# A change to a kernel

A Trainium2 kernel in Tile for eight cores. Each change is traced through the code before it is run; then its result is given, and at the end why.

## The inputs

From the reference program:

~~~python
D_MODEL = 1024
BATCH = 1
SEQ = 1024
DEPTH = 1
CHUNK = 64
HEAD_DIM = 64
A_HEADS = 4
A_LEFT_CHUNKS = 8
A_MAX_REL = 128
B_HEADS = 4
C_HEADS = 4
IDX_HEADS = 4
IDX_DIM = 64
TOPK_MAX = 256
N_BRANCH = 3
MIX_W = 256
D_FF = 2816
CONV_W = 3
Q_BLOCK = 128
ROPE_THETA = 10000.0
EPS = 1e-6
NEG = -1e30
COL_SIZES = (MIX_W, MIX_W, MIX_W,
             MIX_W, MIX_W, MIX_W, B_HEADS,
             MIX_W, HEAD_DIM, HEAD_DIM,
             IDX_HEADS * IDX_DIM, IDX_DIM, IDX_HEADS,
             N_BRANCH * D_MODEL)
N_IN = sum(COL_SIZES)
kernel_name = "hybrid_streaming_encoder"
_drawn_inputs = setup_float32
def setup_float32(seed: int = 0) -> dict:
    key = jax.random.key(0)
    ks = jax.random.split(key, 16)
    f32 = jnp.float32
    nrm = lambda k, shape, s: jax.random.normal(k, shape, f32) * s
    return {
        'x': nrm(ks[0], (BATCH, SEQ, D_MODEL), 1.0),
        'c': nrm(ks[1], (BATCH, D_MODEL), 1.0),
        'w_ada': nrm(ks[2], (DEPTH, D_MODEL, 6 * D_MODEL), D_MODEL ** -0.5),
        'b_ada': nrm(ks[3], (DEPTH, 6 * D_MODEL), 0.01),
        'norm_g': 1.0 + nrm(ks[4], (DEPTH, 4, D_MODEL), 0.05),
        'w_in': nrm(ks[5], (DEPTH, D_MODEL, N_IN), D_MODEL ** -0.5),
        'b_gate': nrm(ks[6], (DEPTH, N_BRANCH, D_MODEL), 0.01),
        'rel_table': nrm(ks[7], (DEPTH, A_HEADS, 2 * A_MAX_REL + 1), 0.2),
        'b_forget': jax.random.uniform(ks[8], (DEPTH, B_HEADS), f32, 1.0, 4.0),
        'w_branch': nrm(ks[9], (DEPTH, N_BRANCH, MIX_W, D_MODEL), MIX_W ** -0.5),
        'w_out': nrm(ks[10], (DEPTH, D_MODEL, D_MODEL), D_MODEL ** -0.5),
        'w_up': nrm(ks[11], (DEPTH, D_MODEL, 2 * D_FF), D_MODEL ** -0.5),
        'conv_w': nrm(ks[12], (DEPTH, CONV_W, D_FF), CONV_W ** -0.5),
        'conv_b': nrm(ks[13], (DEPTH, D_FF), 0.01),
        'w_down': nrm(ks[14], (DEPTH, D_FF, D_MODEL), D_FF ** -0.5),
    }
def setup_float32(seed=0):
    import zlib
    import numpy as np
    out = dict(_drawn_inputs(seed))
    spreads = {}
    factors = {'b_ada': 2.851, 'b_gate': 28.165, 'rel_table': 4.098, 'conv_b': 8.0}
    for name, (base, spread) in spreads.items():
        noise = np.random.default_rng([zlib.crc32(name.encode()), seed]).standard_normal(out[name].shape)
        drawn = base * np.exp(spread * noise) if base else spread * noise
        out[name] = __import__('jax').numpy.asarray(drawn.astype(out[name].dtype))
    for name, factor in factors.items():
        out[name] = (out[name] * factor).astype(out[name].dtype)
    return out
def setup_inputs():
    return {k: jnp.asarray(v).astype(jnp.bfloat16) for k, v in setup_float32(0).items()}
~~~

## The kernel

This version passes the check below.

~~~python
import numpy as np
import ml_dtypes
from concourse import mybir
import concourse.bass as bass
BF = mybir.dt.bfloat16
F16 = mybir.dt.float16
F32 = mybir.dt.float32
AL = mybir.AluOpType
AF = mybir.ActivationFunctionType
AX = mybir.AxisListType
G8 = [list(range(8))]
NEG = -1e30
NIT = 13
def input_shard_spec():
    return {}
def _consts():
    bf = ml_dtypes.bfloat16
    ident = np.eye(128, dtype=np.float32)
    anti = ident[::-1].copy()
    cb = np.concatenate([ident, anti, np.ones((128, 128), np.float32)], 1).astype(bf)
    tri = np.triu(np.ones((128, 128), np.float32))
    cf = np.concatenate([tri - 1.0, np.ones((128, 128), np.float32)], 1).astype(np.float32)
    q = np.arange(128)[:, None]
    bm = np.zeros((2, 128, 2, 1024), np.float32)
    for dl in range(8):
        k = np.arange(128)[None]
        a = np.zeros((128, 128), np.float32)
        if dl == 0:
            a[(q < 64) & (k >= 64)] = NEG
        if dl == 4:
            a[(q >= 64) & (k < 64)] = NEG
        if dl > 4:
            a[:] = NEG
        b = np.zeros((128, 128), np.float32)
        if dl == 0:
            b[k > q] = NEG
        for w, m in ((0, a), (1, b)):
            bm[w, :, 0, (7 - dl) * 128:(8 - dl) * 128] = m
            bm[w, :, 1, dl * 128:(dl + 1) * 128] = m.T
    pos = np.arange(1024, dtype=np.float32)
    inv = (10000.0 ** (-np.arange(0, 64, 2, dtype=np.float32) / 64)).astype(np.float32)
    ang = np.tile((pos[:, None] * inv[None]).T, (4, 1))
    rot = np.zeros((128, 128), np.float32)
    for h in range(2):
        for i in range(32):
            rot[h * 64 + 32 + i, h * 64 + i] = -1.0
            rot[h * 64 + i, h * 64 + 32 + i] = 1.0
    cso = np.stack([np.concatenate([np.cos(ang)[:, c * 128:c * 128 + 128], np.sin(ang)[:, c * 128:c * 128 + 128], rot], 1) for c in range(8)]).astype(np.float16)
    fl = np.zeros((8, 128, 16), np.float32)
    adm = np.zeros((8, 128, 1024), np.float32)
    for c in range(8):
        fl[c, :, 0] = float(c < 4)
        fl[c, :, 1] = float(c >= 4)
        if c >= 4:
            fl[c, :, 4 + c - 4] = -1.0
        if c > 0:
            fl[c, :, 8 + c - 1] = 1.0
        adm[c] = np.where((np.arange(1024) // 64)[None] > ((c * 128 + np.arange(128)) // 64)[:, None], NEG, 0.0)
    return cb, cf, bm.reshape(2, 128, 2048).astype(bf), cso, fl, adm.astype(bf)
def kernel(tc, ins, outs):
    nc = tc.nc
    cb_n, cf_n, bm_n, cso_n, fl_n, adm_n = _consts()
    cb_d = nc.inline_tensor(cb_n, name="c_bf")
    cf_d = nc.inline_tensor(cf_n, name="c_f")
    bm_d = nc.inline_tensor(bm_n, name="c_bm")
    cso_d = nc.inline_tensor(cso_n, name="c_cso")
    fl_d = nc.inline_tensor(fl_n, name="c_fl")
    adm_d = nc.inline_tensor(adm_n, name="c_adm")
    dscr = nc.dram_tensor("d_scr", [512], BF)
    pid = nc.sync.partition_id()
    isb = pid // 4
    colh = pid * 64 + isb * 512
    x_d = ins["x"][0]
    win = ins["w_in"][0].rearrange("(k p) n -> p k n", p=128)
    wad = ins["w_ada"][0].rearrange("(k p) n -> p k n", p=128)
    wup = ins["w_up"][0].rearrange("(k p) n -> p k n", p=128)
    wdn = ins["w_down"][0].rearrange("(k p) n -> p k n", p=128)
    wbr = ins["w_branch"][0].rearrange("b (k p) n -> p (b k) n", p=128)
    wou = ins["w_out"][0].rearrange("(k p) n -> p k n", p=128)
    def pool(fn, **kw):
        cm = fn(**kw)
        return cm, cm.__enter__()
    cP, P = pool(tc.sbuf_pool, name="per", bufs=1)
    cZ, ZP = pool(tc.sbuf_pool, name="zone", bufs=1)
    TAGS = {"mT": "a2k", "x1b": "a2k", "yo0": "ysb0", "yo1": "ysb1", "gT": "tg", "hm": "tz", "F": "tz2", "yc": "tz2"}
    def T(shape, dt, name):
        return P.tile(shape, dt, name=name, tag=TAGS.get(name, name))
    def Z(kb, shape, dt, name):
        return ZP.tile(shape, dt, name=name, tag=name, offset=int(kb * 1024))
    cPS, PS = pool(tc.psum_pool, name="psb", bufs=2)
    cPB, PB = pool(tc.psum_pool, name="pss", bufs=4)
    def big(dt=F32, n=1024):
        return PS.tile([128, n], dt, name="big")
    def sml(dt=F32, n=512):
        return PB.tile([128, n], dt, name="sml")
    mm = nc.tensor.matmul
    V = nc.vector
    S = nc.scalar
    g = nc.gpsimd
    SYNC = mybir.DependencyInfo(mybir.DependencyClass.Sync, mybir.DependencyReason.DATA)
    issued = []
    hold = []
    def ld(out, src, nbytes, win_=1 << 20):
        d = nc.sync.dma_start(out=out, in_=src)
        acc = 0
        for i_, b_ in reversed(issued):
            acc += b_
            if acc >= win_:
                tc.add_manual_dep(d.ins, i_.name, SYNC, reason="pace")
                break
        if hold:
            tc.add_manual_dep(d.ins, hold.pop().ins.name, SYNC, reason="pace")
        issued.append((d.ins, nbytes))
        return d
    cMS = tc.manual_schedule()
    cMS.__enter__()
    MB = 1 << 20
    cb = T([128, 384], BF, "cb")
    P1 = T([88, 128], BF, "P1")
    ld(P1[32:40, :], ins["c"][0].rearrange("(k p) -> k p", p=128), 2048)
    ld(P1[0:32, :], ins["norm_g"][0].rearrange("a (k p) -> (a k) p", p=128), 8192)
    ld(P1[40:88, :], ins["b_ada"][0].rearrange("(k p) -> k p", p=128), 12288)
    ld(cb[:], cb_d[:, :], 98304)
    ident = cb[:, 0:128]
    anti = cb[:, 128:256]
    onesb = cb[:, 256:384]
    wa1 = Z(32, [128, 8, 256], BF, "wa1")
    ld(wa1[:], wad[:, :, bass.ds(pid * 256, 256)], MB // 2)
    xo = T([128, 1024], BF, "xo")
    ld(xo[:], x_d[bass.ds(pid * 128, 128), :], MB // 4)
    relr = T([1, 257], BF, "relr")
    ld(relr[:], ins["rel_table"][0][bass.ds(pid % 4, 1), :], 514)
    cso = Z(141, [128, 384], F16, "cso")
    wC = Z(44, [128, 8, 712], BF, "wC")
    ld(cso[:], cso_d[bass.ds(pid, 1), :, :].rearrange("a p f -> (a p) f"), 98304, 700000)
    for k in range(0, 4, 2):
        ld(wC[:, k:k + 2, :], win[:, k:k + 2, 1536:2248], 364544, 1500000)
    qcT = T([128, 4, 128], BF, "qcT")
    qiT = T([64, 4, 128], BF, "qiT")
    kvo = T([128, 256], BF, "kvo")
    kvall = Z(88, [128, 8, 256], BF, "kvall")
    kcT = kvall[64:128, :, 0:128]
    kiT = kvall[0:64, :, 0:128]
    lfo = T([128, 8], BF, "lfo")
    lfall = T([128, 8, 8], BF, "lfall")
    lq = T([128, 8], F32, "lq")
    fb32 = T([128, 4], F32, "fb32")
    zk = Z(8, [128, 128], F16, "zk")
    tk1 = Z(9, [128, 128], F16, "tk1")
    tk2 = Z(10, [128, 128], F16, "tk2")
    wi = T([128, 4], F32, "wi")
    zq = Z(11, [128, 512], F16, "zq")
    dw = T([128, 4, 128], BF, "dw")
    tq1 = Z(12, [128, 512], F16, "tq1")
    tq2 = Z(13, [128, 512], F16, "tq2")
    qTa = Z(60, [128, 1024], BF, "qTa")
    kTa = Z(62, [128, 1024], BF, "kTa")
    vh = T([128, 8, 65], BF, "vh")
    drow = T([1, 256], BF, "drow")
    d32 = T([1, 2], F32, "d32")
    drz = T([1, 256], BF, "drz")
    F = T([128, 256], BF, "F")
    V.memset(drz[:], 0.0)
    V.memset(kvo[:, 192:256], 1.0)
    pw2 = T([128, NIT + 2], F32, "pw2")
    for i in range(NIT + 2):
        g.memset(pw2[:, i:i + 1], 2.0 ** -i)
    g.memset(qTa[64:96, :], 0.0)
    g.memset(qTa[96:128, :], 1.0)
    g.memset(kTa[64:128, :], 0.0)
    g.memset(kTa[64:65, :], 1.0)
    g.memset(vh[:, :, 64:65], 1.0)
    mhalf = T([128, 8], F32, "mhalf")
    V.memset(mhalf[:], -0.5)
    dum = T([128, 2], F32, "dum")
    S.activation(out=dum[:, 0:1], in_=mhalf[:, 0:1], func=AF.Tanh)
    P1T = T([128, 88], F32, "P1T")
    p = sml(BF, 1024)
    nc.tensor.transpose(p[:, 0:88], P1[:], ident[0:88, 0:88])
    V.tensor_copy(out=P1T[:], in_=p[:, 0:88])
    ngT, cT, baT = P1T[:, 0:32], P1T[:, 32:40], P1T[:, 40:88]
    cth = T([128, 8], F32, "cth")
    S.activation(out=cth[:], in_=cT, func=AF.Tanh, scale=0.5)
    cact = T([128, 8], BF, "cact")
    ch = T([128, 8], F32, "ch")
    V.tensor_scalar(out=ch[:], in0=cT, scalar1=0.5, scalar2=None, op0=AL.mult)
    V.scalar_tensor_tensor(out=cact[:], in0=cth[:], scalar=1.0, in1=ch[:], op0=AL.add, op1=AL.mult)
    m1 = T([128, 2], F32, "m1")
    p = sml()
    for i in range(7):
        mm(p[:, 0:384], lhsT=ident, rhs=cb[:], start=i == 0, stop=i == 6)
    p = sml()
    for f in range(2):
        for k in range(8):
            mm(p[:, f:f + 1], lhsT=wa1[:, k, f * 128:f * 128 + 128], rhs=cact[:, k:k + 1], start=k == 0, stop=k == 7)
    V.tensor_copy(out=m1[:], in_=p[:, 0:2])
    p = sml()
    for i in range(14):
        mm(p[:, 0:256], lhsT=wa1[:, i % 8, 0:128], rhs=wa1[:, i % 8, :], start=i == 0, stop=i == 13)
    def gather(dst, srcap, pat="R p f -> S p R f", kind="repeat"):
        with tc.collective(replica_groups=G8, shared_outs=[dst], sems=1) as cc:
            (rv,) = cc.sems
            n = cc.remote_dma_broadcast_einops(dst, srcap, remote_sem=rv, **{kind: pat})
            cc.wait_inc(rv, n, acquire=[dst])
    def rstd(out, src, n):
        V.tensor_scalar(out=out, in0=src, scalar1=1.0 / 1024, scalar2=1e-6, op0=AL.mult, op1=AL.add)
        g.tensor_tensor(out=out, in0=out, in1=mhalf[:, 0:n], op=AL.pow)
    M1 = T([128, 8, 2], F32, "M1")
    a1 = T([128, 8], F32, "a1")
    b1 = T([128, 8], F32, "b1")
    jq = T([128, 1024], BF, "jq")
    s0 = T([128, 2], F32, "s0")
    xn = Z(0, [128, 1024], BF, "xn")
    with tc.collective(replica_groups=G8, shared_outs=[M1[:]], sems=1) as cc:
        n_ = cc.remote_dma_broadcast_einops(M1[:], m1[:], remote_sem=cc.sems[0], repeat="R p f -> S p R f")
        hold.append(S.activation(out=jq[:], in_=xo[:], func=AF.Square, accum_out=s0[:, 0:1]))
        for k in range(4, 8, 2):
            ld(wC[:, k:k + 2, :], win[:, k:k + 2, 1536:2248], 364544, 1500000)
        rotm = cso[:, 256:384]
        bfo = T([128, 4], BF, "bfo")
        ld(bfo[:], ins["b_forget"][0:1, :].to_broadcast([128, 4]), 1024)
        bg3 = T([3, 128], BF, "bg3")
        ld(bg3[:], ins["b_gate"][0].flatten()[bass.ds(pid * 384, 384)].rearrange("(a f) -> a f", a=3), 768)
        P2 = T([88, 128], BF, "P2")
        fl = T([128, 16], F32, "fl")
        ld(fl[:], fl_d[bass.ds(pid, 1), :, :].rearrange("a p f -> (a p) f"), 8192)
        rstd(s0[:, 1:2], s0[:, 0:1], 1)
        V.tensor_scalar(out=xn[:], in0=xo[:], scalar1=s0[:, 1:2], scalar2=None, op0=AL.mult)
        cc.wait_inc(cc.sems[0], n_, acquire=[M1[:]])
    M1f = M1[:].rearrange("p r f -> p (r f)")
    V.tensor_tensor(out=b1[:], in0=M1f[:, 0:8], in1=baT[:, 0:8], op=AL.add)
    V.tensor_tensor(out=a1[:], in0=M1f[:, 8:16], in1=baT[:, 8:16], op=AL.add)
    V.scalar_tensor_tensor(out=a1[:], in0=a1[:], scalar=1.0, in1=ngT[:, 0:8], op0=AL.add, op1=AL.mult)
    hTo = T([128, 8, 128], BF, "hTo")
    hTh = [Z(16, [128, 8, 512], BF, "hTh0"), Z(24, [128, 8, 512], BF, "hTh1")]
    for q4 in range(4):
        p = sml(BF, 1024)
        for e in range(2):
            k = q4 * 2 + e
            nc.tensor.transpose(p[:, e * 128:e * 128 + 128], xn[:, k * 128:k * 128 + 128], ident)
        for e in range(2):
            k = q4 * 2 + e
            if q4 % 2 == 0:
                S.activation(out=hTo[:, k, :], in_=p[:, e * 128:e * 128 + 128], func=AF.Identity, scale=a1[:, k:k + 1], bias=b1[:, k:k + 1])
            else:
                V.tensor_scalar(out=hTo[:, k, :], in0=p[:, e * 128:e * 128 + 128], scalar1=a1[:, k:k + 1], scalar2=b1[:, k:k + 1], op0=AL.mult, op1=AL.add)
    def qrope(w):
        ws_ = slice(w * 256, w * 256 + 256)
        V.tensor_tensor(out=v2(tq1[:, ws_]), in0=v2(zq[:, ws_]), in1=b2_(cso[:, 0:128]), op=AL.mult)
        p = sml()
        mm(p[:, 0:256], lhsT=rotm, rhs=zq[:, ws_], start=True, stop=True)
        V.tensor_tensor(out=v2(tq2[:, ws_]), in0=v2(p[:, 0:256]), in1=b2_(cso[:, 128:256]), op=AL.mult)
        dst = (qiT, qcT)[w]
        for hf in range(2):
            dv = dst[w * 64:w * 64 + 64].rearrange("p (g e) s -> p g e s", e=2)[:, :, hf, :]
            sl = slice(hf * 64, hf * 64 + 64)
            V.tensor_tensor(out=dv, in0=v2(tq1[sl, ws_]), in1=v2(tq2[sl, ws_]), op=AL.add)
    b2_ = lambda a: a.rearrange("p (g s) -> p g s", g=1).to_broadcast([128, 2, 128])
    v2 = lambda a: a.rearrange("p (g s) -> p g s", g=2)
    with tc.collective(replica_groups=G8, shared_outs=[hTh[0][:], hTh[1][:], kvall[:], lfall[:]], sems=4) as cc:
        def hsend(hf):
            return cc.remote_dma_broadcast_einops(hTh[hf][:], hTo[:, hf * 4:hf * 4 + 4, :].rearrange("p k s -> p (k s)"), remote_sem=cc.sems[hf], repeat="R p f -> S p R f")
        ns = [hsend(0)]
        p = sml()
        pk_ = p[:, 0:128]
        p2_ = sml()
        for k in range(8):
            mm(pk_[0:64, :], lhsT=wC[:, k, 644:708], rhs=hTo[:, k, :], start=k == 0, stop=k == 7, tile_position=(0, 0))
        for k in range(8):
            mm(pk_[64:128, :], lhsT=wC[:, k, 260:324], rhs=hTo[:, k, :], start=k == 0, stop=k == 7, tile_position=(0, 64))
        for k in range(8):
            mm(p2_[:, 0:64], lhsT=hTo[:, k, :], rhs=wC[:, k, 324:388], start=k == 0, stop=k == 7)
        for c0 in (0, 708):
            o_ = 64 if c0 == 0 else 68
            for k in range(8):
                mm(p2_[:, o_:o_ + 4], lhsT=hTo[:, k, :], rhs=wC[:, k, c0:c0 + 4], start=k == 0, stop=k == 7)
        S.activation(out=zk[:], in_=pk_, func=AF.Copy)
        p = sml()
        mm(p[:, 0:128], lhsT=rotm, rhs=zk[:], start=True, stop=True)
        V.tensor_tensor(out=tk1[:], in0=zk[:], in1=cso[:, 0:128], op=AL.mult)
        S.activation(out=kvo[:, 128:192], in_=p2_[:, 0:64], func=AF.Copy)
        S.activation(out=wi[:], in_=p2_[:, 68:72], func=AF.Copy, scale=1.0 / 32)
        V.tensor_tensor(out=tk2[:], in0=p[:, 0:128], in1=cso[:, 128:256], op=AL.mult)
        kadd = V.tensor_tensor(out=kvo[:, 0:128], in0=tk1[:], in1=tk2[:], op=AL.add)
        V.tensor_tensor(out=fb32[:], in0=p2_[:, 64:68], in1=bfo[:], op=AL.add)
        nkv = cc.remote_dma_broadcast_einops(kvall[:], kvo[:], remote_sem=cc.sems[2], repeat="R p f -> S p R f")
        ns.append(hsend(1))
        V.tensor_copy(out=d32[:, 0:1], in_=relr[:, 256:257])
        V.tensor_scalar(out=drow[:, 0:256], in0=relr[:, 1:257], scalar1=d32[:, 0:1], scalar2=None, op0=AL.subtract)
        def qproj(w):
            p = sml()
            for gi, c0 in (((0, 388), (1, 516)) if w == 0 else ((0, 4), (1, 132))):
                for k in range(8):
                    mm(p[:, gi * 128:gi * 128 + 128], lhsT=wC[:, k, c0:c0 + 128], rhs=hTo[:, k, :], start=k == 0, stop=k == 7)
            S.activation(out=zq[:, w * 256:w * 256 + 256], in_=p[:, 0:256], func=AF.Copy, scale=1.0 if w == 0 else 0.125)
        qproj(0)
        S.activation(out=lq[:, 0:4], in_=fb32[:], func=AF.Abs)
        S.activation(out=lq[:, 0:4], in_=lq[:, 0:4], func=AF.Exp, scale=-1.0)
        S.activation(out=lq[:, 0:4], in_=lq[:, 0:4], func=AF.Ln, bias=1.0)
        qrope(0)
        for h in range(4):
            V.tensor_scalar(out=dw[:, h, :], in0=ident, scalar1=wi[:, h:h + 1], scalar2=None, op0=AL.mult)
        V.scalar_tensor_tensor(out=lq[:, 4:8], in0=fb32[:], scalar=0.0, in1=lq[:, 0:4], op0=AL.min, op1=AL.subtract)
        V.tensor_copy(out=lfo[:, 0:4], in_=lq[:, 4:8])
        V.tensor_tensor(out=lfo[:, 4:8], in0=lq[:, 4:8], in1=lfo[:, 0:4], op=AL.subtract)
        qproj(1)
        p = sml()
        for i in range(4):
            mm(p[:], lhsT=hTo[:, i % 8, :], rhs=wC[:, i % 8, 4:516], start=i == 0, stop=i == 3)
        cc.wait_inc(cc.sems[2], nkv, acquire=[kvall[:]])
        nlf = cc.remote_dma_broadcast_einops(lfall[:], lfo[:], remote_sem=cc.sems[3], repeat="R p f -> S p R f")
        for hf in range(2):
            cc.wait_inc(cc.sems[hf], ns[hf], acquire=[hTh[hf][:]])
        cc.wait_inc(cc.sems[3], nlf, acquire=[lfall[:]])
    hold.append(kadd)
    adm = T([128, 1024], BF, "adm")
    ld(adm[:], adm_d[bass.ds(pid, 1), :, :].rearrange("a p f -> (a p) f"), MB // 4)
    wgl = Z(98, [128, 8, 384], BF, "wgl")
    for k in range(0, 8, 4):
        ld(wgl[:, k:k + 4, :], win[:, k:k + 4, bass.ds(pid * 384 + 2248, 384)], 393216)
    cf = T([128, 256], F32, "cf")
    ld(cf[:], cf_d[:, :], 131072)
    tri, onesf = cf[:, 0:128], cf[:, 128:256]
    wqk = Z(142, [128, 8, 128], BF, "wqk")
    ld(wqk[:, :, 0:64], win[:, :, bass.ds(colh, 64)], MB // 4)
    ld(wqk[:, :, 64:128], win[:, :, bass.ds(colh + 256, 64)], MB // 4)
    ld(dscr[256:512].rearrange("(a f) -> a f", a=1), drz[:], 0)
    ld(dscr[0:256].rearrange("(a f) -> a f", a=1), drow[:], 0)
    ld(F[:], bass.AP(tensor=dscr, offset=0, ap=[[1, 128], [1, 256]]), 65536)
    bm = Z(56, [128, 2048], BF, "bm")
    ld(bm[:], bm_d[bass.ds(isb, 1), :, :].rearrange("a p f -> (a p) f"), MB // 2)
    ws = Z(144, [128, 8, 64], BF, "ws")
    ld(ws[:], win[:, :, bass.ds(colh + 512, 64)], MB // 4)
    ld(P2[0:22, :], ins["conv_b"][0].rearrange("(k p) -> k p", p=128), 5632)
    ld(P2[22:88, :], ins["conv_w"][0].rearrange("a (k p) -> (a k) p", p=128), 16896)
    wa2 = Z(36, [128, 8, 512], BF, "wa2")
    for k in range(0, 8, 4):
        ld(wa2[:, k:k + 4, :], wad[:, k:k + 4, bass.ds(pid * 512 + 2048, 512)], MB // 2)
    hv = [t_[:].rearrange("p r (k s) -> p r k s", k=4) for t_ in hTh]
    def hT(k, r0, nr):
        return hv[k // 4][:, r0:r0 + nr, k % 4, :]
    def vproj(t):
        p = sml()
        for e in range(4):
            for k in range(8):
                mm(p[:, e * 64:e * 64 + 64], lhsT=hT(k, t + e, 1)[:, 0, :], rhs=ws[:, k, :], start=k == 0, stop=k == 7)
        S.activation(out=vh[:, t:t + 4, 0:64], in_=p[:, 0:256].rearrange("p (e f) -> p e f", e=4), func=AF.Copy)
    rl = Z(0, [128, 4, 1024], BF, "rl")
    def idx(hp, n):
        if n == 0:
            p = big()
            pv = p[:].rearrange("p (e f) -> p e f", e=2)
            ps = [pv[:, 0, :], pv[:, 1, :]]
        else:
            ps = [sml()[:], sml()[:]]
        for e in range(2):
            mm(ps[e], lhsT=qiT[:, hp * 2 + e, :], rhs=kiT[:, n * 4:n * 4 + 4, :], start=True, stop=True)
        o = rl[:, hp * 2:hp * 2 + 2, n * 512:n * 512 + 512]
        for o_, i_ in ([(o, pv)] if n == 0 else [(o[:, 0, :], ps[0]), (o[:, 1, :], ps[1])]):
            if hp == 0:
                S.activation(out=o_, in_=i_, func=AF.Relu)
            else:
                V.tensor_scalar(out=o_, in0=i_, scalar1=0.0, scalar2=None, op0=AL.max)
    idx(0, 0)
    idx(1, 0)
    idx(0, 1)
    idx(1, 1)
    qrope(1)
    st = T([128, 4], F32, "st")
    mb = T([128, 2], BF, "mb")
    sc = Z(77, [128, 1024], BF, "sc")
    ck = Z(79, [128, 1024], BF, "ck")
    gt = Z(81, [128, 1024], BF, "gt")
    eq = Z(83, [128, 1024], BF, "eq")
    ms = Z(85, [128, 1024], BF, "ms")
    W = T([128, NIT + 2], F32, "W")
    f1 = T([128, 8, 4], F32, "f1")
    lf = T([128, 8], F32, "lf")
    pf = T([128, 8], F32, "pf")
    def forget1():
        g.tensor_tensor(out=f1[:], in0=lfall[:, :, 0:4], in1=lfall[:, :, 4:8], op=AL.add)
        g.tensor_tensor(out=f1[:], in0=f1[:], in1=fl[:, 4:8].rearrange("p (a f) -> p a f", a=1).to_broadcast([128, 8, 4]), op=AL.mult)
        g.tensor_tensor(out=f1[:, :, 0:2], in0=f1[:, :, 0:2], in1=f1[:, :, 2:4], op=AL.add)
        g.tensor_tensor(out=lf[:], in0=f1[:, :, 0], in1=f1[:, :, 1], op=AL.add)
    def forget2a():
        V.tensor_tensor_scan(out=pf[:], data0=onesb[:, 0:1].to_broadcast([128, 8]), data1=lf[:], initial=0.0, op0=AL.mult, op1=AL.add)
    forget1()
    for n in range(2):
        sl = slice(n * 512, n * 512 + 512)
        p = sml()
        for h in range(4):
            mm(p[:], lhsT=dw[:, h, :], rhs=rl[:, h, sl], start=h == 0, stop=h == 3)
        S.activation(out=ck[:, sl], in_=p[:], func=AF.Copy)
        V.tensor_reduce(out=st[:, n:n + 1], in_=ck[:, sl], axis=AX.X, op=AL.max, apply_absolute_value=True)
        if n == 0:
            V.tensor_tensor(out=sc[:, sl], in0=ck[:, sl], in1=adm[:, sl], op=AL.add)
    V.tensor_tensor(out=st[:, 2:3], in0=st[:, 0:1], in1=st[:, 1:2], op=AL.max)
    V.tensor_scalar(out=mb[:, 0:1], in0=st[:, 2:3], scalar1=1.02, scalar2=1e-30, op0=AL.mult, op1=AL.add)
    V.tensor_tensor(out=W[:], in0=pw2, in1=mb[:, 0:1].to_broadcast([128, NIT + 2]), op=AL.mult)
    V.tensor_tensor(out=sc[:, sl], in0=ck[:, sl], in1=adm[:, sl], op=AL.add)
    BM, BMT = bm[:, 0:1024], bm[:, 1024:2048]
    tz = T([128, 256], BF, "tz")
    tz2 = T([128, 256], BF, "tz2")
    bff = T([128, 4], F32, "bff")
    fo = T([128, 8], F32, "fo")
    fa = T([128, 8], F32, "fa")
    ncum = T([128, 8], F32, "ncum")
    c3 = T([128, 3, 8], BF, "c3")
    maxf = T([128, 8], F32, "maxf")
    negm = T([128, 8], BF, "negm")
    abs_ = [Z(o_, [128, 1024], BF, "abs%d" % i_) for i_, o_ in enumerate((73, 75, 50, 52))]
    jab = Z(48, [128, 1024], BF, "jab")
    tg8 = T([128, 8, 384], BF, "tg")
    tg = tg8[:].rearrange("p r (f s) -> p (r f) s", f=3)
    tgl = Z(92, [128, 8, 384], BF, "tgl")
    bgT = T([128, 3], F32, "bgT")
    def qkproj(n):
        p = sml()
        for k in range(8):
            mm(p[:], lhsT=wqk[:, k, :], rhs=hT(k, n * 4, 4), start=k == 0, stop=k == 7)
        S.activation(out=qTa[0:64, n * 512:n * 512 + 512], in_=p[0:64, :], func=AF.Copy, scale=0.125)
        S.activation(out=kTa[0:64, n * 512:n * 512 + 512], in_=p[64:128, :], func=AF.Copy)
    def forget2():
        p = sml()
        mm(p[:, 0:8], lhsT=tri, rhs=lf[:], start=True, stop=False)
        mm(p[:, 0:8], lhsT=onesf, rhs=pf[:], start=False, stop=True)
        S.activation(out=ncum[:], in_=p[:, 0:8], func=AF.Copy)
        for c in range(3):
            g.tensor_copy(out=c3[:, c, :], in_=ncum[:])
            if c < 2:
                g.tensor_tensor(out=ncum[:], in0=ncum[:], in1=c3[:, c, :], op=AL.subtract)
    def forget3():
        for n in range(2):
            p = sml()
            for t in range(4):
                mm(p[96:99, t * 128:t * 128 + 128], lhsT=c3[:, :, n * 4 + t], rhs=ident, start=True, stop=True, tile_position=(0, 96))
            S.activation(out=kTa[96:99, n * 512:n * 512 + 512], in_=p[96:99, :], func=AF.Copy)
    def bias1():
        p = sml()
        mm(p[:, 0:256], lhsT=anti, rhs=F[:], start=True, stop=True)
        S.activation(out=tz[:], in_=p[:, 0:256], func=AF.Copy, scale=fl[:, 0:1])
        g.tensor_tensor(out=BMT[:, 0:256], in0=BMT[:, 0:256], in1=tz[:], op=AL.add)
    def bias2():
        p = sml(BF, 1024)
        for dl in range(2):
            nc.tensor.transpose(p[:, (1 - dl) * 128:(2 - dl) * 128], tz[:, dl * 128:dl * 128 + 128], ident)
        S.activation(out=tz2[:], in_=p[:, 0:256], func=AF.Copy)
        g.tensor_tensor(out=BM[:, 768:1024], in0=BM[:, 768:1024], in1=tz2[:], op=AL.add)
    def pass1(i):
        w = (i + 1) * 128
        p = big()
        o = (7 - i) * 128
        for n in range(0, w, 512):
            e = min(w, n + 512)
            bs = [(a0, a1) for a0, a1 in ((n, min(e, (i - 3) * 128)), (max(n, (i - 1) * 128), e)) if a1 > a0]
            mm(p[:, n:e], lhsT=qTa[:, i * 128:i * 128 + 128], rhs=kTa[:, n:e], start=True, stop=not bs)
            for q_, (a0, a1) in enumerate(bs):
                mm(p[:, a0:a1], lhsT=ident, rhs=BM[:, o + a0:o + a1], start=False, stop=q_ == len(bs) - 1)
        S.activation(out=abs_[i % 4][:, 0:w], in_=p[:, 0:w], func=AF.Copy)
    def pmax(i):
        w = (i + 1) * 128
        V.tensor_scalar(out=jab[:, 0:w], in0=abs_[i % 4][:, 0:w], scalar1=1.0, scalar2=None, op0=AL.mult, op1=AL.max, accum_out=maxf[:, i:i + 1])
    def negrow(n):
        sl = slice(n * 4, n * 4 + 4)
        V.tensor_scalar(out=negm[:, sl], in0=maxf[:, sl], scalar1=-1.0, scalar2=None, op0=AL.mult)
        p = sml()
        for i in range(4):
            mm(p[64:65, i * 128:i * 128 + 128], lhsT=negm[:, n * 4 + i:n * 4 + i + 1], rhs=ident, start=True, stop=True, tile_position=(0, 64))
        S.activation(out=qTa[64:65, n * 512:n * 512 + 512], in_=p[64:65, :], func=AF.Copy)
    PT = {}
    PTO = [64 * 1024]
    def pass2(j):
        w = (8 - j) * 128
        p = big()
        for n in range(0, w, 512):
            e = min(w, n + 512)
            bs = [(a0, a1) for a0, a1 in ((n, min(e, 256)), (max(n, 512), e)) if a1 > a0]
            mm(p[:, n:e], lhsT=kTa[:, j * 128:j * 128 + 128], rhs=qTa[:, j * 128 + n:j * 128 + e], start=True, stop=not bs)
            for q_, (a0, a1) in enumerate(bs):
                mm(p[:, a0:a1], lhsT=ident, rhs=BMT[:, a0:a1], start=False, stop=q_ == len(bs) - 1)
        pt = Z(PTO[0] / 1024, [128, w], BF, "PT%d" % j)
        PTO[0] += w * 2
        S.activation(out=pt[:], in_=p[:, 0:w], func=AF.Exp)
        PT[j] = pt
    def gates(fc, ns_=(0, 1), eng=g):
        for n in ns_:
            p = sml()
            for k in range(8):
                mm(p[:], lhsT=wgl[:, k, fc * 128:fc * 128 + 128], rhs=hT(k, n * 4, 4), start=k == 0, stop=k == 7)
            tv = tgl[:, n * 4:n * 4 + 4, fc * 128:fc * 128 + 128]
            S.activation(out=tv, in_=p[:].rearrange("p (s f) -> p s f", s=4), func=AF.Tanh, scale=0.5, bias=bgT[:, fc:fc + 1])
            if eng is None:
                continue
            eng.tensor_scalar(out=tv, in0=tv, scalar1=1.0, scalar2=None, op0=AL.add)
    def gbias():
        p = sml(BF, 1024)
        nc.tensor.transpose(p[:, 0:3], bg3[0:3, :], ident[0:3, 0:3])
        S.activation(out=bgT[:], in_=p[:, 0:3], func=AF.Copy, scale=0.5)
    m2 = T([128, 4], F32, "m2")
    def m2mm():
        p = sml()
        for f in range(4):
            for k in range(8):
                mm(p[:, f:f + 1], lhsT=wa2[:, k, f * 128:f * 128 + 128], rhs=cact[:, k:k + 1], start=k == 0, stop=k == 7)
        S.activation(out=m2[:], in_=p[:, 0:4], func=AF.Copy)
    def wbload():
        w = Z(136, [128, 6, 1024], BF, "wb")
        for k in range(0, 6, 2):
            ld(w[:, k:k + 2, :], wbr[:, k:k + 2, :], MB // 2)
        return w
    def woload():
        w = Z(120, [128, 8, 1024], BF, "wo")
        for k in range(0, 8, 2):
            ld(w[:, k:k + 2, :], wou[:, k:k + 2, :], MB // 2)
        return w
    tt = T([128, NIT + 2], F32, "tt")
    dd = T([128, NIT + 2], F32, "dd")
    cn = T([128, NIT + 2], F32, "cn")
    V.memset(tt[:, 0:1], 0.0)
    yab = T([128, 8, 64], BF, "yab")
    rc = T([128, 8], F32, "rc")
    pvs = []
    def abpv():
        for hf in range(2):
            p = sml()
            pv = p[:, 0:260].rearrange("p (i d) -> p i d", i=4)
            for i in range(4):
                I = hf * 4 + i
                for j in range(I + 1):
                    mm(pv[:, i, :], lhsT=PT[j][:, (I - j) * 128:(I - j) * 128 + 128], rhs=vh[:, j, :], start=j == 0, stop=j == I)
            pvs.append(pv)
    late = {}
    def fill(i):
        if i == 0:
            forget2a()
            gbias()
            gates(0, (0,))
            qkproj(0)
            forget2()
            bias1()
            qkproj(1)
            bias2()
            forget3()
            for q_ in range(4):
                pass1(q_)
            vproj(0)
            vproj(4)
            late["wo"] = woload()
            late["wb"] = wbload()
        elif i == 5:
            pmax(0)
            pmax(1)
            pass1(4)
            pass1(5)
        elif i == 6:
            pmax(2)
            pmax(3)
            pass1(6)
            pass1(7)
            negrow(0)
            gates(0, (1,))
        elif i == 8:
            pmax(4)
            pmax(5)
            gates(1, (0,))
            m2mm()
        elif i == 9:
            pmax(6)
            pmax(7)
            negrow(1)
            for j in range(5):
                pass2(j)
    for i in range(NIT):
        V.tensor_scalar(out=ck[:], in0=sc[:], scalar1=tt[:, i:i + 1], scalar2=None, op0=AL.is_ge, op1=AL.add, accum_out=cn[:, i:i + 1])
        V.tensor_scalar(out=dd[:, i:i + 1], in0=cn[:, i:i + 1], scalar1=255.5, scalar2=W[:, i:i + 1], op0=AL.is_ge, op1=AL.mult)
        V.scalar_tensor_tensor(out=tt[:, i + 1:i + 2], in0=dd[:, i:i + 1], scalar=W[:, i + 1:i + 2], in1=tt[:, i:i + 1], op0=AL.subtract, op1=AL.add)
        fill(i)
    wb, wo = late["wb"], late["wo"]
    lohi = T([128, 4], F32, "lohi")
    rem = T([128, 1], F32, "rem")
    V.tensor_tensor(out=lohi[:, 0:1], in0=tt[:, NIT:NIT + 1], in1=W[:, NIT:NIT + 1], op=AL.subtract)
    V.tensor_tensor(out=lohi[:, 1:2], in0=tt[:, NIT:NIT + 1], in1=W[:, NIT:NIT + 1], op=AL.add)
    V.tensor_scalar(out=ck[:], in0=sc[:], scalar1=lohi[:, 0:1], scalar2=None, op0=AL.is_ge, op1=AL.add, accum_out=lohi[:, 2:3])
    for j in range(5, 8):
        pass2(j)
    gates(1, (1,))
    abpv()
    gates(2, (0,))
    pre = Z(44, [128, 1024], F16, "pre")
    V.scalar_tensor_tensor(out=eq[:], in0=sc[:], scalar=lohi[:, 1:2], in1=ck[:], op0=AL.is_lt, op1=AL.mult, accum_out=lohi[:, 3:4])
    V.tensor_tensor(out=rem[:], in0=lohi[:, 3:4], in1=lohi[:, 2:3], op=AL.subtract)
    V.tensor_scalar(out=rem[:], in0=rem[:], scalar1=256.5, scalar2=None, op0=AL.add)
    V.tensor_tensor_scan(out=pre[:], data0=onesb[:, 0:1].to_broadcast([128, 1024]), data1=eq[:], initial=0.0, op0=AL.mult, op1=AL.add)
    V.tensor_scalar(out=gt[:], in0=pre[:], scalar1=rem[:, 0:1], scalar2=None, op0=AL.is_gt)
    V.tensor_tensor(out=eq[:], in0=eq[:], in1=gt[:], op=AL.mult)
    V.tensor_tensor(out=ck[:], in0=ck[:], in1=eq[:], op=AL.subtract)
    V.tensor_scalar(out=ms[:], in0=ck[:], scalar1=1.0, scalar2=-NEG, op0=AL.subtract, op1=AL.mult)
    for hf in range(2):
        pv = pvs[hf]
        V.reciprocal(out=rc[:, hf * 4:hf * 4 + 4], in_=pv[:, :, 64])
        V.tensor_tensor(out=yab[:, hf * 4:hf * 4 + 4, :], in0=pv[:, :, 0:64], in1=rc[:, hf * 4:hf * 4 + 4].rearrange("p (i a) -> p i a", a=1).to_broadcast([128, 4, 64]), op=AL.mult)
    ya2 = T([128, 8, 64], BF, "ya2")
    nm = T([128, 4], F32, "nm")
    rcc = T([128, 4], F32, "rcc")
    yc = T([128, 4, 64], BF, "yc")
    pcs = [Z(104 + 2 * h, [128, 1024], BF, "pc%d" % h) for h in range(4)]
    pts = [Z(112 + 2 * h, [128, 1024], BF, "ptc%d" % h) for h in range(4)]
    def catt(h):
        p = big()
        for n in range(2):
            mm(p[:, n * 512:n * 512 + 512], lhsT=qcT[64:128, h, :], rhs=kcT[:, n * 4:n * 4 + 4, :], start=True, stop=False)
            mm(p[:, n * 512:n * 512 + 512], lhsT=ident, rhs=ms[:, n * 512:n * 512 + 512], start=False, stop=True)
        V.tensor_reduce(out=nm[:, h:h + 1], in_=p[:], axis=AX.X, op=AL.max, negate=True)
        S.activation(out=pcs[h][:], in_=p[:], func=AF.Exp, bias=nm[:, h:h + 1])
    def ctr(h):
        p = sml(BF, 1024)
        for j in range(8):
            nc.tensor.transpose(p[:, j * 128:j * 128 + 128], pcs[h][:, j * 128:j * 128 + 128], ident)
        if h == 2:
            S.activation(out=pts[h][:], in_=p[:], func=AF.Copy)
        else:
            V.tensor_copy(out=pts[h][:], in_=p[:])
    yT = T([128, 6, 128], BF, "yT")
    def cpv(hp):
        p = sml()
        pv = p[:, 0:130].rearrange("p (i d) -> p i d", i=2)
        for e in range(2):
            h = hp * 2 + e
            for j in range(8):
                mm(pv[:, e, :], lhsT=pts[h][:, j * 128:j * 128 + 128], rhs=kvall[:, j, 128:193], start=j == 0, stop=j == 7)
        V.reciprocal(out=rcc[:, hp * 2:hp * 2 + 2], in_=pv[:, :, 64])
        V.tensor_tensor(out=yc[:, hp * 2:hp * 2 + 2, :], in0=pv[:, :, 0:64], in1=rcc[:, hp * 2:hp * 2 + 2].rearrange("p (i a) -> p i a", a=1).to_broadcast([128, 2, 64]), op=AL.mult)
    def cyt(hp):
        p = sml(BF, 1024)
        nc.tensor.transpose(p[:, 0:128], yc[:, hp * 2:hp * 2 + 2, :].rearrange("p h d -> p (h d)"), ident)
        V.tensor_copy(out=yT[:, 4 + hp, :], in_=p[:, 0:128])
    prs = T([128, 8, 128], BF, "prs")
    ysb = [T([128, 512], BF, "ysb0"), T([128, 512], BF, "ysb1")]
    pt_ = T([128, 512], BF, "pt_")
    def bprod(b, half):
        p = sml()
        for f in range(4):
            d = half * 4 + f
            for k in range(2):
                mm(p[:, f * 128:f * 128 + 128], lhsT=wb[:, b * 2 + k, d * 128:d * 128 + 128], rhs=yT[:, b * 2 + k, :], start=k == 0, stop=k == 1)
        return p
    def abranch(half):
        pv = prs[:, half * 4:half * 4 + 4, :].rearrange("p f s -> p (f s)")
        for b in range(2):
            p = bprod(b, half)
            tgv = tg[:, b * 8 + half * 4:b * 8 + half * 4 + 4, :].rearrange("p f s -> p (f s)")
            S.activation(out=ysb[b][:], in_=p[:], func=AF.Copy)
            V.tensor_tensor(out=pv if b == 0 else pt_[:], in0=tgv, in1=ysb[b][:], op=AL.mult)
        V.tensor_tensor(out=pv, in0=pv, in1=pt_[:], op=AL.add)
    M2 = T([128, 8, 4], F32, "M2")
    Gb = T([128, 2, 1024], BF, "Gb")
    P2T = T([128, 88], F32, "P2T")
    def gbc(w):
        p = big()
        for k in range(8):
            mm(p[:, k * 128:k * 128 + 128], lhsT=G12[:, w * 8 + k:w * 8 + k + 1].to_broadcast([128, 128]), rhs=ident, start=True, stop=True)
        S.activation(out=Gb[:, w, :], in_=p[:], func=AF.Copy)
    catt(0)
    catt(1)
    gates(2, (1,), V)
    catt(2)
    ctr(0)
    fcols = [(c, min(512, 2816 - c)) for c in range(0, 2816, 512)]
    wz = 0.0
    wus = {}
    for part in (2816, 0):
        for c0, cw in fcols:
            w = Z(wz, [128, 8, cw], BF, "wu%d" % int(wz))
            for k in range(0, 8, 4):
                ld(w[:, k:k + 4, :], wup[:, k:k + 4, part + c0:part + c0 + cw], cw * 1024)
            wus[part + c0] = w
            wz += cw / 64
    gather(ya2[:], yab[:], "R p S f -> S p R f", "rearrange")
    with tc.collective(replica_groups=G8, shared_outs=[tg8[:], M2[:]], sems=2) as cc:
        n0_ = cc.remote_dma_broadcast_einops(M2[:], m2[:], remote_sem=cc.sems[0], repeat="R p f -> S p R f")
        n1_ = cc.remote_dma_broadcast_einops(tg8[:], tgl[:], remote_sem=cc.sems[1], rearrange="R p S f -> S p R f")
        cc.wait_inc(cc.sems[0], n0_, acquire=[M2[:]])
        cc.wait_inc(cc.sems[1], n1_, acquire=[tg8[:]])
    M2f = M2[:].rearrange("p r f -> p (r f)")
    mod2 = T([128, 32], F32, "mod2")
    g.tensor_tensor(out=mod2[:], in0=M2f, in1=baT[:, 16:48], op=AL.add)
    G12 = T([128, 16], BF, "G12")
    g.tensor_tensor(out=G12[:, 0:8], in0=mod2[:, 0:8], in1=ngT[:, 8:16], op=AL.mult)
    g.tensor_scalar(out=G12[:, 0:8], in0=G12[:, 0:8], scalar1=0.5, scalar2=None, op0=AL.mult)
    g.tensor_tensor(out=G12[:, 8:16], in0=mod2[:, 24:32], in1=ngT[:, 24:32], op=AL.mult)
    a2 = T([128, 8], F32, "a2")
    g.tensor_tensor(out=a2[:], in0=mod2[:, 16:24], in1=ngT[:, 16:24], op=AL.mult)
    g.tensor_tensor(out=a2[:], in0=a2[:], in1=ngT[:, 16:24], op=AL.add)
    b2 = mod2[:, 8:16]
    ctr(1)
    catt(3)
    cpv(0)
    p = sml(BF, 1024)
    yf = ya2[:].rearrange("p h d -> p (h d)")
    for k in range(4):
        nc.tensor.transpose(p[:, k * 128:k * 128 + 128], yf[:, k * 128:k * 128 + 128], ident)
    S.activation(out=yT[:, 0:4, :].rearrange("p k s -> p (k s)"), in_=p[:, 0:512], func=AF.Copy)
    ctr(2)
    abranch(0)
    cyt(0)
    ctr(3)
    abranch(1)
    cpv(1)
    gbc(0)
    p = sml(BF, 1024)
    nc.tensor.transpose(p[:, 0:88], P2[:], ident[0:88, 0:88])
    S.activation(out=P2T[:], in_=p[:, 0:88], func=AF.Copy)
    cyt(1)
    S.activation(out=dum[:, 1:2], in_=mhalf[:, 0:1], func=AF.Gelu_apprx_tanh)
    mT = T([128, 8, 128], BF, "mT")
    for half in range(2):
        p = bprod(2, half)
        tgv = tg[:, 16 + half * 4:20 + half * 4, :].rearrange("p f s -> p (f s)")
        mv = mT[:, half * 4:half * 4 + 4, :].rearrange("p f s -> p (f s)")
        V.tensor_tensor(out=mv, in0=tgv, in1=p[:], op=AL.mult)
        V.tensor_tensor(out=mv, in0=mv, in1=prs[:, half * 4:half * 4 + 4, :].rearrange("p f s -> p (f s)"), op=AL.add)
    pys = []
    for n in range(2):
        p = sml()
        for k in range(8):
            mm(p[:], lhsT=mT[:, k, :], rhs=wo[:, k, n * 512:n * 512 + 512], start=k == 0, stop=k == 7)
        pys.append(p)
    s2 = T([128, 8], F32, "s2")
    yG = Z(104, [128, 1024], F32, "yG")
    x1 = T([128, 1024], F32, "x1")
    x1b = T([128, 1024], BF, "x1b")
    hs_ = [slice(0, 512), slice(512, 1024)]
    jx = T([128, 1024], BF, "jx")
    sx = T([128, 1], F32, "sx")
    g.tensor_scalar(out=sx[:], in0=s0[:, 0:1], scalar1=1.0 / 1024, scalar2=None, op0=AL.mult)
    def rs(col):
        V.tensor_scalar(out=s2[:, col + 2:col + 3], in0=s2[:, col:col + 1], scalar1=s2[:, col + 1:col + 2], scalar2=1e-6, op0=AL.add, op1=AL.add)
        g.tensor_tensor(out=s2[:, col + 2:col + 3], in0=s2[:, col + 2:col + 3], in1=mhalf[:, 0:1], op=AL.pow)
        return s2[:, col + 2:col + 3]
    def norm2(pys, scale, w):
        S.activation(out=jq[:, hs_[0]], in_=pys[0][:], func=AF.Square, scale=scale, accum_out=s2[:, 0:1])
        S.activation(out=jq[:, hs_[1]], in_=pys[1][:], func=AF.Square, scale=scale, accum_out=s2[:, 1:2])
        V.tensor_tensor(out=yG[:, hs_[0]], in0=pys[0][:], in1=Gb[:, w, hs_[0]], op=AL.mult)
        r = rs(0)
        V.tensor_tensor(out=yG[:, hs_[1]], in0=pys[1][:], in1=Gb[:, w, hs_[1]], op=AL.mult)
        return r
    wp = big()
    for i in range(19):
        mm(wp[:, 0:512], lhsT=mT[:, i % 8, :], rhs=wo[:, i % 8, 0:512], start=i == 0, stop=i == 18)
    for n in range(2):
        S.activation(out=jq[:, hs_[n]], in_=pys[n][:], func=AF.Square, scale=0.5 / 32, accum_out=s2[:, n:n + 1])
        V.tensor_tensor(out=yG[:, hs_[n]], in0=pys[n][:], in1=Gb[:, 0, hs_[n]], op=AL.mult)
        V.scalar_tensor_tensor(out=jx[:, hs_[n]], in0=yG[:, hs_[n]], scalar=2.0 / 1024, in1=xo[:, hs_[n]], op0=AL.mult, op1=AL.mult, accum_out=s2[:, 4 + n:5 + n])
        S.activation(out=jq[:, hs_[n]], in_=yG[:, hs_[n]], func=AF.Square, scale=1.0 / 32, accum_out=s2[:, 6 + n:7 + n])
    r = rs(0)
    V.tensor_tensor(out=s2[:, 4:5], in0=s2[:, 4:5], in1=s2[:, 5:6], op=AL.add)
    V.tensor_tensor(out=s2[:, 6:7], in0=s2[:, 6:7], in1=s2[:, 7:8], op=AL.add)
    V.scalar_tensor_tensor(out=s2[:, 4:5], in0=s2[:, 6:7], scalar=r, in1=s2[:, 4:5], op0=AL.mult, op1=AL.add)
    V.scalar_tensor_tensor(out=s2[:, 4:5], in0=s2[:, 4:5], scalar=r, in1=sx[:, 0:1], op0=AL.mult, op1=AL.add)
    V.tensor_scalar(out=s2[:, 6:7], in0=s2[:, 4:5], scalar1=0.0, scalar2=1e-6, op0=AL.max, op1=AL.add)
    g.tensor_tensor(out=s2[:, 6:7], in0=s2[:, 6:7], in1=mhalf[:, 0:1], op=AL.pow)
    r2 = s2[:, 6:7]
    for n in range(2):
        V.scalar_tensor_tensor(out=x1[:, hs_[n]], in0=yG[:, hs_[n]], scalar=r, in1=xo[:, hs_[n]], op0=AL.mult, op1=AL.add)
    V.tensor_scalar(out=x1b[:, hs_[0]], in0=x1[:, hs_[0]], scalar1=r2, scalar2=None, op0=AL.mult)
    S.activation(out=x1b[:, hs_[1]], in_=x1[:, hs_[1]], func=AF.Copy, scale=r2)
    h2T = T([128, 8, 130], BF, "h2T")
    for k0, k1 in ((0, 4), (4, 7), (7, 8)):
        p = sml(BF, 1024)
        for k in range(k0, k1):
            nc.tensor.transpose(p[:, (k - k0) * 128:(k - k0) * 128 + 128], x1b[:, k * 128:k * 128 + 128], ident)
        for k in range(k0, k1):
            pk = p[:, (k - k0) * 128:(k - k0) * 128 + 128]
            if k0 == 4:
                S.activation(out=h2T[:, k, 2:130], in_=pk, func=AF.Identity, scale=a2[:, k:k + 1], bias=b2[:, k:k + 1])
            else:
                V.tensor_scalar(out=h2T[:, k, 2:130], in0=pk, scalar1=a2[:, k:k + 1], scalar2=b2[:, k:k + 1], op0=AL.mult, op1=AL.add)
    hl = T([128, 16], BF, "hl")
    V.tensor_copy(out=hl[:].rearrange("p (k c) -> p k c", c=2), in_=h2T[:, :, 128:130])
    hall = T([128, 8, 16], BF, "hall")
    gather(hall[:], hl[:])
    gbc(1)
    gT = T([128, 22, 128], BF, "gT")
    uT = Z(132, [128, 22, 128], BF, "uT")
    wd = Z(88, [128, 22, 1024], BF, "wd")
    for f in range(0, 22, 2):
        ld(wd[:, f:f + 2, :], wdn[:, f:f + 2, :], MB // 2)
    cPB.__exit__(None, None, None)
    cPS.__exit__(None, None, None)
    cPS, PS = pool(tc.psum_pool, name="psy", bufs=2)
    cPB, PB = pool(tc.psum_pool, name="psf", bufs=6)
    for c0, cw in fcols:
        w = wus[2816 + c0]
        nf = cw // 128
        p = PB.tile([128, 512], F32, name="pf_")
        for f in range(nf):
            for k in range(8):
                mm(p[:, f * 128:f * 128 + 128], lhsT=w[:, k, f * 128:f * 128 + 128], rhs=h2T[:, k, 2:130], start=k == 0, stop=k == 7)
        S.activation(out=gT[:, c0 // 128:c0 // 128 + nf, :].rearrange("p f s -> p (f s)"), in_=p[:, 0:cw], func=AF.Copy)
    cbT = P2T[:, 0:22]
    cwT = P2T[:, 22:88].rearrange("p (j f) -> p j f", j=3)
    hm = T([128, 8, 16], F32, "hm")
    V.tensor_tensor(out=hm[:], in0=hall[:], in1=fl[:, 8:16].rearrange("p (r a) -> p r a", a=1).to_broadcast([128, 8, 16]), op=AL.mult)
    hs = T([128, 16], F32, "hs")
    V.tensor_reduce(out=hs[:], in_=hm[:].rearrange("p r f -> p f r"), axis=AX.X, op=AL.add)
    V.tensor_copy(out=h2T[:, :, 0:2], in_=hs[:].rearrange("p (k c) -> p k c", c=2))
    pys = [PS.tile([128, 512], F32, name="py_") for n in range(2)]
    cvs = {}
    def wdown(fs, ns=(0, 1)):
        for f in fs:
            for n in ns:
                mm(pys[n][:], lhsT=uT[:, f, :], rhs=wd[:, f, n * 512:n * 512 + 512], start=f == 0, stop=f == 21)
    def gelu(ci, eng):
        c0, cw = fcols[ci]
        nf = cw // 128
        gl = Z(142 + (ci % 2), [128, 4, 128], BF, "gl%d" % ci)
        S.activation(out=gl[:, 0:nf, :], in_=cvs[ci][:, 0:nf, :], func=AF.Gelu_apprx_tanh)
        eng.tensor_tensor(out=uT[:, c0 // 128:c0 // 128 + nf, :], in0=gl[:, 0:nf, :], in1=gT[:, c0 // 128:c0 // 128 + nf, :], op=AL.mult)
    for ci, (c0, cw) in enumerate(fcols):
        w = wus[c0]
        nf = cw // 128
        F0 = c0 // 128
        cv = Z(138 + 2 * (ci % 2), [128, 4, 128], F32, "cv%d" % ci)
        cvs[ci] = cv
        pp = []
        for f in range(nf):
            p = PB.tile([128, 512], F32, name="pf_")
            for k in range(8):
                mm(p[:, 0:130], lhsT=w[:, k, f * 128:f * 128 + 128], rhs=h2T[:, k, :], start=k == 0, stop=k == 7)
            pp.append(p)
        for f in range(nf):
            S.activation(out=cv[:, f, :], in_=pp[f][:, 2:130], func=AF.Identity, scale=cwT[:, 2, F0 + f:F0 + f + 1], bias=cbT[:, F0 + f:F0 + f + 1])
        for f0 in range(0, nf, 2):
            for j in (1, 0):
                for f in (f0, f0 + 1):
                    V.scalar_tensor_tensor(out=cv[:, f, :], in0=pp[f][:, j:j + 128], scalar=cwT[:, j, F0 + f:F0 + f + 1], in1=cv[:, f, :], op0=AL.mult, op1=AL.add)
        if ci > 0:
            gelu(ci - 1, g)
        if ci > 1:
            wdown(range(F0 - 8, F0 - 4))
    gelu(5, V)
    for n in range(2):
        wdown(range(16, 22), (n,))
    yG = Z(144, [128, 1024], F32, "yG2")
    r = norm2(pys, 1.0 / 32, 1)
    cMS.__exit__(None, None, None)
    fin = Z(0, [128, 2, 8, 512], BF, "fin")
    ov = outs[0][0].rearrange("(r p) f -> p r f", p=128)
    yos = []
    for n in range(2):
        yo = T([128, 512], BF, "yo%d" % n)
        V.scalar_tensor_tensor(out=yo[:], in0=yG[:, hs_[n]], scalar=r, in1=x1[:, hs_[n]], op0=AL.mult, op1=AL.add)
        yos.append(yo)
    with tc.collective(replica_groups=G8, shared_outs=[fin[:]], sems=2) as cc:
        ns = [cc.remote_dma_broadcast_einops(fin[:, n, :, :], yos[n][:], remote_sem=cc.sems[n], repeat="R p f -> S p R f") for n in range(2)]
        for n in range(2):
            cc.wait_inc(cc.sems[n], ns[n], acquire=[fin[:, n, :, :]])
    for n in range(2):
        nc.sync.dma_start(out=ov[:, :, hs_[n]], in_=fin[:, n, :, :])
    for cm in (cPB, cPS, cZ, cP):
        cm.__exit__(None, None, None)
~~~

## The check

Each version is built for the chip and then run in the instruction-level simulator with its race detector on. The run must end, and the outputs must be finite and agree with the reference within bounds. A version can fail by a data race, a semaphore race, a deadlock, NaN or inf, wrong values, a read of memory that it has not written, or a refusal by the build. The simulator fills memory that was never written with NaN and refuses most reads of bytes that still belong to an earlier tile. Tile gives a tile its slot at its first write; tiles of one tag take their slots in the order in which the code first writes them, while other ready work may be reordered; a deadlock over slots is found when the kernel is built.

## Change 1, to the kernel above

~~~diff
--- before.py
+++ after.py
@@ -2,6 +2,8 @@
 import ml_dtypes
 from concourse import mybir
 import concourse.bass as bass
+from concourse.libnrt import CoreAddress, logical_to_physical_core_id
+from concourse.replica_groups import get_dma_mask_from_physical
 BF = mybir.dt.bfloat16
 F16 = mybir.dt.float16
 F32 = mybir.dt.float32
@@ -852,10 +854,23 @@
         V.scalar_tensor_tensor(out=yo[:], in0=yG[:, hs_[n]], scalar=r, in1=x1[:, hs_[n]], op0=AL.mult, op1=AL.add)
         yos.append(yo)
     with tc.collective(replica_groups=G8, shared_outs=[fin[:]], sems=2) as cc:
-        ns = [cc.remote_dma_broadcast_einops(fin[:, n, :, :], yos[n][:], remote_sem=cc.sems[n], repeat="R p f -> S p R f") for n in range(2)]
+        for arm in tc.SwitchCoreId([mybir.EngineType.Pool], n=128):
+            base = arm.logical - arm.logical % 8
+            phys = [logical_to_physical_core_id(base + r_, 0) for r_ in range(8)]
+            me = arm.logical % 8
+            if me == 0:
+                cc.wait_entry_barrier(synchronizes=[fin[:]])
+                cnt = sum(bin(get_dma_mask_from_physical(phys[r_], phys[0])).count("1") for r_ in range(1, 8))
+                for n in range(2):
+                    cc.wait_inc(cc.sems[n], cnt, acquire=[fin[:, n, :, :]])
+            else:
+                dst = CoreAddress.from_physical(phys[0])
+                for n in range(2):
+                    cc.remote_dma(fin[:, n, me, :], yos[n][:], remote_sem=cc.sems[n], pid=dst.pnc, routing_id=dst.rid, dma_engine_mask=get_dma_mask_from_physical(phys[me], phys[0]))
+    with tc.If(pid == 0):
         for n in range(2):
-            cc.wait_inc(cc.sems[n], ns[n], acquire=[fin[:, n, :, :]])
-    for n in range(2):
-        nc.sync.dma_start(out=ov[:, :, hs_[n]], in_=fin[:, n, :, :])
+            nc.sync.dma_start(out=ov[:, 0, hs_[n]], in_=yos[n][:])
+        for n in range(2):
+            nc.sync.dma_start(out=ov[:, 1:8, hs_[n]], in_=fin[:, n, 1:8, :])
     for cm in (cPB, cPS, cZ, cP):
         cm.__exit__(None, None, None)
~~~

### Trace

1. Hunks in diff order.
- Imports: `CoreAddress`, `logical_to_physical_core_id`, `get_dma_mask_from_physical`. No device memory touched.
- Inside the last collective: the two broadcasts of `yos[n]` into `fin[:, n, :, :]` give way to `tc.SwitchCoreId([Pool], n=128)`. The arm with `me == 0` does an entry-barrier wait and two `wait_inc`; the other arms do two `cc.remote_dma` each into `fin[:, n, me, :]`. The semaphores are still `cc.sems[0]` and `cc.sems[1]`.
- The two common `wait_inc` and the two full output DMAs are removed.
- New `tc.If(pid == 0)`: two DMAs from `yos[n]` to `ov[:, 0, ...]` and two from `fin[:, n, 1:8, :]` to `ov[:, 1:8, ...]`.

2. Names. `pid` comes from `nc.sync.partition_id()` at the top and already serves `isb = pid // 4` and many `bass.ds` offsets. `hs_`, `yos`, `fin` and `ov` are all defined before the new reads. `base`, `phys`, `me`, `cnt` and `dst` are Python values set in the arm before use. `arm.logical` runs over 128 values.

3. Arms by hand.
- logical 0: base 0, `phys` holds the physical ids of 0..7, `me` = 0, the receiver.
- logical 1: base 0, me 1, sends to `phys[0]`.
- logical 7: base 0, me 7, sends to `phys[0]`.
- logical 127: base 120, me 7, sends to the core of logical 120.

With eight cores only arms 0..7 run. Each group of eight is self-contained, so no arm addresses a core outside its group.

4. Shapes. `fin` is `[128, 2, 8, 512]` BF, 16 KiB per partition at zone offset 0. `fin[:, n, me, :]` is `[128, 512]`, and `yos[n]` is `[128, 512]` BF: equal shape and dtype. For me = 1, n = 0 the row starts at element 512; for me = 7, n = 1 it starts at (8 + 7) × 512 = 7680 and ends at 8192, the end of the tile. No two senders share a destination row, so no two remote writes overlap.

5. Semaphore counts. Does the receiver wait for what arrives? The sender r uses the mask `get_dma_mask_from_physical(phys[me], phys[0])` with me = r. The receiver sums the one-bits of `get_dma_mask_from_physical(phys[r_], phys[0])` for r_ = 1..7. The arguments agree in order and value. If each set engine posts one increment, both sides give the same total, with no term for r = 0 because core 0 sends nothing. The Trainium skill's DMA page says each participating engine's last descriptor is a strongly ordered +1, landing after that engine's data, and that only the full count means all data landed. Here the wait is for the full sum over seven senders, separately for n = 0 on `sems[0]` and n = 1 on `sems[1]`. An early completion from n = 1 cannot fill the count of n = 0. How `cc.remote_dma` turns its mask into increments is not printed; the matching expressions give no sign of disagreement.

6. Can a sender write `fin` on core 0 while that core still reads older bytes there? `fin` lies at zone offset 0, over `wu0` and `wu8` (8 KiB each for cw = 512), read by the up-projection matmuls for part 2816. The receiver arm names `wait_entry_barrier(synchronizes=[fin[:]])`, and `shared_outs=[fin[:]]` stays. The earlier broadcasts had no printed wait on the sender either, so readiness belongs to the collective object. Core 0 no longer sends, so its explicit barrier wait takes the place of the one a send would carry. The sender's part of the handshake lies inside `cc.remote_dma`, which is not shown. The weights in question were also consumed well before `yos`, because the peers' own final halves need the same long chain; that is timing only and does not order the cores.

7. Source lifetime. On cores 1..7 `yos[n]` has tags ysb0 and ysb1, whose earlier tenants `ysb[b]` were last read in `abranch`. No later tile takes those tags, so nothing overwrites the source during the send.

8. Removed waits. The common `wait_inc` on every core goes. On cores 1..7 nothing raises their `sems`, so no wait there could be met, and none is issued: the waits sit under `me == 0`. On core 0 the two waits acquire `fin[:, n, :, :]` on Pool, before the Sync DMA that reads it, and Tile tracks that access. On core 0 both waits have their senders, with the matching total of step 5; no hang appears there.

9. Reads on core 0. `fin[:, n, 0, :]` is never written there. The new output reads `fin[:, n, 1:8, :]`, exactly the rows filled by me = 1..7. Row 0 comes from `yos[n]`, written locally by VectorE. So unwritten bytes are not read. Output rows: `ov` index r is block r of 128 rows, r = 0 from core 0, r = 1..7 from the sender of that number: `xo` was loaded at `pid * 128`, so the placement is right. Both halves n cover all 1024 columns.

10. Is `tc.If(pid == 0)` legal? The documented form is a comparison of a runtime value, `rv < n`. The equality form on the same kind of value is not printed anywhere else. The block holds only `nc.sync` DMAs, and `pid` lives on Sync, so the condition is available to the engine needing it. If equality were a plain Python comparison, the block would get False; nothing printed settles it.

11. Output on cores 1..7. Those cores write nothing to `outs[0]`. The printed check speaks of the outputs agreeing with the reference, without saying from which core they are taken. If every core's copy counts, seven remain unwritten NaN. The lines that decide this are left out. The change itself assumes core 0's copy is the one taken.

12. Weighing. Values, shapes, rows and counts close on the printed lines. The riskiest new access is the Sync read of `fin[:, n, 1:8, :]`, closed by `cc.wait_inc(cc.sems[n], cnt, acquire=[fin[:, n, :, :]])` on core 0 with matched masks. The remaining risks are the unwritten copies on cores 1..7 first, then builder acceptance of the switch and the equality. The forecast is a pass.

Verdict before the run: it passes the check (chance of passing: 66 in 100).

### Result

The version passed the check.

## Why change 1 passed

A near version read memory that it had not written, or went out of bounds:

~~~text
concourse.bass_interp.WorkerFailure: Worker process crashed during simulation: 3 (exit code 1), 4 (exit code 1)
Worker 3 raised RuntimeError: Attempt to read data for sbuf tensor fin_1880 (id: 172) accessed memory that's potentially conflicting with
- wu0_996 (line 91, id: 129)
(The other workers' errors are in this exception's `raised`, and on stderr.)
~~~

From that version to this one:

~~~diff
--- before.py
+++ after.py
@@ -868,8 +868,9 @@
                 for n in range(2):
                     cc.remote_dma(fin[:, n, me, :], yos[n][:], remote_sem=cc.sems[n], pid=dst.pnc, routing_id=dst.rid, dma_engine_mask=get_dma_mask_from_physical(phys[me], phys[0]))
-    for n in range(2):
-        nc.sync.dma_start(out=ov[:, 0, hs_[n]], in_=yos[n][:])
-    for n in range(2):
-        nc.sync.dma_start(out=ov[:, 1:8, hs_[n]], in_=fin[:, n, 1:8, :])
+    with tc.If(pid == 0):
+        for n in range(2):
+            nc.sync.dma_start(out=ov[:, 0, hs_[n]], in_=yos[n][:])
+        for n in range(2):
+            nc.sync.dma_start(out=ov[:, 1:8, hs_[n]], in_=fin[:, n, 1:8, :])
     for cm in (cPB, cPS, cZ, cP):
         cm.__exit__(None, None, None)
~~~

The easiest place to break was the output code. `fin` is now filled only on core 0, since every sender targets `phys[0]`, and only the `me == 0` arm announces arrivals.

In the near version every core ran the reads of `fin[:, n, 1:8, :]`. The message names workers 3 and 4 as crashed and prints worker 3's error: the bytes read as `fin` were potentially conflicting with `wu0`. `fin = Z(0, [128, 2, 8, 512], ...)` is 16 KiB from offset 0, over `wu0` at 0 to 8 KiB, and no sender wrote `fin` on those cores. The checker's rule, taken from the message, refuses bytes that may still belong to an earlier tile. A wait does not help there: `cc.wait_inc` executes nothing itself, and at the join the Switch pads the other arms to the largest count, so the Sync reads are released without any data.

`with tc.If(pid == 0):` confines all four output DMAs to core 0. There rows 1 to 7 come from senders 1 to 7, row 0 comes from local `yos[n]`, and the `fin` reads wait for `cnt`, summed from the same mask calls the senders use, `get_dma_mask_from_physical(phys[r_], phys[0])`. The DMA page says each participating engine posts an ordered +1.

On a chip. No chip run of this version is shown, and a pass in the simulator leaves that open.

The trace in hindsight. Steps 5 and 9 decided it for core 0: matching masks, and rows 1 to 7 read.

Step 8, "nothing raises their `sems`": the join pads the other arms to the largest count. Its "no wait there could be met, and none is issued" is therefore false as well: an access of `fin` after the join would wait on those cores too, and the padding meets that wait. Step 8, "the two waits acquire `fin[:, n, :, :]` on Pool": they only declare the count, and core 0's later Sync reads wait for it.

The trace saw that cores 1 to 7 receive nothing but never tested their reads of `fin`, which the near version shows is what the `If` prevents.

The pass settles step 11 (the other copies are not required by the check) and step 10 (equality is accepted). Steps 3, 5 and 6 rest partly on unprinted behaviour of the switch, mask and send.

To carry over. When a broadcast becomes a gather to one core, check that every later read of the landing buffer is confined to that core, since on the others its bytes may still belong to an earlier tile.
